# A change to a kernel

A Trainium2 kernel in raw Bass. Each change is traced through the code before it is run; then its result is given, and at the end why.

## The inputs

From the reference program:

~~~python
D_MODEL = 2048
BATCH = 1
SEQ = 256
DEPTH = 1
HEAD_DIM = 128
LRU_BLOCKS = 6
LRU_BD = 128
LRU_W = LRU_BLOCKS * LRU_BD
LRU_C = 8.0
CONV_W = 4
SWA_HEADS = 6
SWA_W = SWA_HEADS * HEAD_DIM
DILATED_PATTERNS = ((128, 1), (512, 4), (2048, 16))
SB_HEADS = 4
SB_W = SB_HEADS * HEAD_DIM
MIX_W = LRU_W + SWA_W + SB_W
IN_W = 2 * LRU_W + 3 * SWA_W + 3 * SB_W
Q_BLOCK = 128
REL_BUCKETS = 32
REL_MAX_DIST = 2048
PEER_HEADS = 8
PEER_NKEYS = 128
PEER_EXPERTS = PEER_NKEYS * PEER_NKEYS
PEER_DQ = 256
PEER_TOPK = 16
TOK_BLOCK = 128
NEG_INF = -1e30
EPS = 1e-6
kernel_name = "hybrid_lru_dilated_stickbreak_peer_block"
_drawn_inputs = setup_inputs
def setup_inputs(seed: int = 0) -> dict:
    key = jax.random.key(seed)
    ks = jax.random.split(key, 24)
    D = D_MODEL
    f32 = jnp.float32
    def nrm(k, shape, s):
        return jax.random.normal(k, shape, f32) * s
    u = jax.random.uniform(ks[13], (DEPTH, LRU_W), f32, minval=0.9, maxval=0.999)
    sig = u ** (1.0 / LRU_C)
    lam = jnp.log(sig) - jnp.log1p(-sig)
    return {
        "x": nrm(ks[0], (BATCH, SEQ, D), 1.0),
        "c": nrm(ks[1], (BATCH, D), 1.0),
        "w_mod": nrm(ks[2], (DEPTH, D, 6 * D), 0.5 * D ** -0.5),
        "b_mod": nrm(ks[3], (DEPTH, 6 * D), 0.02),
        "norm_mix": 1.0 + nrm(ks[4], (DEPTH, D), 0.02),
        "norm_ffn": 1.0 + nrm(ks[5], (DEPTH, D), 0.02),
        "w_in": nrm(ks[6], (DEPTH, D, IN_W), D ** -0.5),
        "conv_w": nrm(ks[7], (DEPTH, CONV_W, LRU_W), CONV_W ** -0.5),
        "conv_b": nrm(ks[8], (DEPTH, LRU_W), 0.02),
        "lru_w_rec": nrm(ks[9], (DEPTH, LRU_BLOCKS, LRU_BD, LRU_BD), LRU_BD ** -0.5),
        "lru_b_rec": nrm(ks[10], (DEPTH, LRU_W), 0.02),
        "lru_w_in": nrm(ks[11], (DEPTH, LRU_BLOCKS, LRU_BD, LRU_BD), LRU_BD ** -0.5),
        "lru_b_in": nrm(ks[12], (DEPTH, LRU_W), 0.02),
        "lru_lambda": lam,
        "rel_bias": nrm(ks[14], (REL_BUCKETS, SWA_HEADS), 0.1),
        "gnorm_lru": 1.0 + nrm(ks[15], (DEPTH, LRU_W), 0.02),
        "gnorm_swa": 1.0 + nrm(ks[16], (DEPTH, SWA_W), 0.02),
        "gnorm_sb": 1.0 + nrm(ks[17], (DEPTH, SB_W), 0.02),
        "w_out": nrm(ks[18], (DEPTH, MIX_W, D), MIX_W ** -0.5),
        "peer_wq": nrm(ks[19], (DEPTH, D, PEER_HEADS * PEER_DQ), D ** -0.5),
        "peer_subkeys": nrm(ks[20], (DEPTH, PEER_HEADS, 2, PEER_NKEYS, PEER_DQ // 2), (PEER_DQ // 2) ** -0.5),
        "peer_u": nrm(ks[21], (DEPTH, PEER_EXPERTS, D), D ** -0.5),
        "peer_v": nrm(ks[22], (DEPTH, PEER_EXPERTS, D), 1.0),
        "final_norm": 1.0 + nrm(ks[23], (D,), 0.02),
    }
def setup_inputs(seed=0):
    import zlib
    import numpy as np
    out = dict(_drawn_inputs(seed))
    spreads = {}
    factors = {'norm_mix': 3.73,
     'conv_b': 2.819,
     'lru_b_rec': 31.574,
     'lru_b_in': 24.613,
     'rel_bias': 3.337,
     'gnorm_lru': 96.27,
     'gnorm_swa': 99.625,
     'gnorm_sb': 124.255,
     'final_norm': 23.201,
     'norm_ffn': 18.718}
    for name, (base, spread) in spreads.items():
        noise = np.random.default_rng([zlib.crc32(name.encode()), seed]).standard_normal(out[name].shape)
        drawn = base * np.exp(spread * noise) if base else spread * noise
        out[name] = jnp.asarray(drawn.astype(out[name].dtype))
    for name, factor in factors.items():
        out[name] = (out[name] * factor).astype(out[name].dtype)
    return out
~~~

## The kernel

This version passes the check below. Parts that the changes do not touch are left out, as marked.

~~~python
from contextlib import ExitStack
import concourse.bass as bass
import numpy as np
from concourse import mybir
P = 128
F32 = mybir.dt.float32
F32R = mybir.dt.float32r
I32 = mybir.dt.int32
U32 = mybir.dt.uint32
ALU = mybir.AluOpType
ACT = mybir.ActivationFunctionType
AX = mybir.AxisListType
T = 256
TT = T // P
D = 2048
KD = D // P
EPS = 1e-6
LRU_N, SWA_H, SB_H = 6, 6, 4
CONV_W = 4
LRU_C = 8.0
HEAD_SCALE = 128.0 ** -0.5
PATTERNS = ((128, 1), (512, 4), (2048, 16))
BUCKETS, MAX_DIST = 32, 2048
NEG_INF = -1e30
TAKEN = -3.0e38
PEER_H, TOPK = 8, 16
HC = 2 * PEER_H
NB = 128
XA, QC, KC, VC, QB, KB, VB, GA, NZ = 0, 6, 10, 14, 18, 24, 30, 36, 42
N_OUT = NZ
N_WQ = N_OUT + KD
N_U = N_WQ + KD
W_RING = 4
N_SLAB = KD
M_G1 = 2 * KD
M_S2 = M_G1 + KD
M_C2 = M_S2 + KD
M_G2 = M_C2 + KD
M_ALL = M_G2 + KD
M_RING0 = 6
M_RING = 4
M_MID = 36
OUT_ORDER = (*range(12, 16), *range(0, 12))
LAST = 3
G2_RING = 2
N1 = 96
N0 = T - N1
PICKS = PEER_H * TOPK
EARLY = 20
HELD = 48
BATCH = 8
V_RING = 8
LAST_V = 4
GT = 4
SPREADS = N0 // GT
HOT_RING = 4
S0_DOTS = 30
Y_BANKS = tuple(range(2, 8))
assert HELD % BATCH == 0 and NB % BATCH == 0 and N0 % GT == 0
PAR = {}
_at = 0
for _name, _n in (("c", KD), ("norm_mix", KD), ("norm_ffn", KD), ("b_mod", 6 * KD),
                  ("conv_w", CONV_W * LRU_N), ("conv_b", LRU_N), ("b_rec", LRU_N), ("b_in", LRU_N),
                  ("lam", LRU_N), ("gnorm", LRU_N + SWA_H + SB_H)):
    PAR[_name] = (_at, _n)
    _at += _n
N_PAR = _at
CST = {"ident": (0, P), "iota": (P, P)}
N_CST = 2 * P
MIX = {"after": (0, P), "strict": (P, T), "bar": (P + T, T), "times": (P + 2 * T, T)}
N_MIX = P + 3 * T
N_SHIFT = T + P
class Steps:
    def __init__(self, engine, sem):
        self.engine, self.sem, self.n = engine, sem, 0
    def did(self, ins):
        ins.then_inc(self.sem, 1)
        self.n += 1
        return self.n
    def settle(self, n=None):
        self.engine.wait_ge(self.sem, self.n if n is None else n)
def hybrid_block(nc, xT, xrow, fnorm, par, cst, mixc, shifts, relb, wmod, wst, lruw, subk, utab, vtab, rel_dram, res_dram, silu_dram, gain_dram, out):
    ctx = ExitStack()
    with ctx:
        def sem(name):
            return ctx.enter_context(nc.semaphore(name))
        base = (nc.sbuf_base + 31) // 32 * 32
        size = (nc.sbuf_usable_end - base) // 4 - 8
        ctx.enter_context(nc.sbuf_tensor("slab", [P, size], F32))
        def at(name, kb, shape, dt=F32):
            assert kb * 256 + int(np.prod(shape)) <= size, name
            return nc.alloc_sbuf_tensor_at(name, [P, *shape], dt, offset=base + int(kb * 1024))
        par_sb = at("par_sb", 0, [N_PAR])
        cst_sb = at("cst_sb", 1, [N_CST])
        ones = at("ones", 2, [P])
        small = at("small", 2.5, [256])
        modv = at("modv", 3.5, [6, KD])
        coef = at("coef", 4, [2, KD])
        ms = at("ms", 4.25, [3, T])
        rstd = at("rstd", 7.25, [3, T])
        picks = at("picks", 10.25, [3, T])
        wraw = at("wraw", 13.5, [W_RING, KD, P])
        wlo = at("wlo", 13.5, [W_RING, KD, P], F32R)
        hid = at("hid", 45.5, [KD, T])
        h_lo = at("h_lo", 45.5, [KD, T], F32R)
        h32 = at("h32", 157.5, [KD, T])
        x0 = at("x0", 61.5, [KD, T])
        squares0 = at("squares0", 189.5, [KD, T])
        mod_first = at("mod_first", 77.5, [4, D])
        diag = at("diag", 205.5, [KD, P])
        relw = at("relw", 109.5, [SWA_H, P])
        rel_rows = at("rel_rows", 112.5, [SWA_H, N_SHIFT])
        shifts_sb = at("shifts_sb", 127.5, [N_SHIFT])
        relb_sb = at("relb_sb", 130, [SWA_H])
        z = at("z", 61.5, [GA, T])
        cx = at("cx", 97.5, [LRU_N, T])
        rg = at("rg", 103.5, [LRU_N, T])
        ig = at("ig", 109.5, [LRU_N, T])
        th = at("th", 115.5, [LRU_N, T])
        vs = at("vs", 121.5, [TT, SWA_H + SB_H, P])
        relbias = at("relbias", 131.5, [SWA_H, T])
        mix_sb = at("mix_sb", 145.5, [N_MIX])
        csil_row = at("csil_row", 149.5, [D])
        mod_ring = [at(f"mod_ring{i}", 157.5 + 8 * i, [D]) for i in range(M_RING)]
        lw = at("lw", 213.5, [2, LRU_N, P])
        zs0, zs1 = at("zs0", 205.5, [SB_H, T]), at("zs1", 209.5, [SB_H, P])
        e0, e1 = at("e0", 137.5, [SB_H, T]), at("e1", 211.5, [SB_H, P])
        sp0, sp1 = at("sp0", 141.5, [SB_H, T]), at("sp1", 189.5, [SB_H, P])
        yc = at("yc", 61.5 + QC, [SB_H, T])
        l1 = at("l1", 97.5, [SWA_H, T])
        l0 = at("l0", 109.5, [SWA_H, P])
        pt0 = at("pt0", 61.5 + QB, [SWA_H, T])
        pt1 = at("pt1", 61.5 + KB, [SWA_H, P])
        squares_a, squares_b = at("squares_a", 91.5, [LRU_N, T]), at("squares_b", 121.5, [SWA_H, T])
        squares_c = at("squares_c", 61.5 + VC, [SB_H, T])
        y_hi = at("y_hi", 189.5, [KD, T], F32R)
        y_lo = at("y_lo", 45.5, [LRU_N + SWA_H, T], F32R)
        yc_lo = at("yc_lo", 61.5 + KC, [SB_H, T], F32R)
        ohi = [at(f"ohi{i}", kb, [D], F32R) for i, kb in enumerate((137.5, 205.5, 97.5, 105.5))]
        g1row = at("g1row", 113.5, [D])
        x1 = at("x1", 77.5, [TT, D])
        row_tmp = at("row_tmp", 4.25, [2, 512])
        row_sq = at("row_sq", 8.25, [512])
        diag_root = at("diag_root", 10.25, [TT, P])
        h_hi = at("h_hi", 61.5, [KD, T], F32R)
        chi = at("chi", 173.5, [4, KD, P], F32R)
        qry = at("qry", 213.5, [4, T])
        eqs = at("eqs", 205.5, [PEER_H, T])
        k = 77.5
        score = at("score", k, [TT, HC, P]); k += 16
        left = at("left", k, [TT, HC, P]); k += 16
        cand = at("cand", k, [PEER_H, T]); k += 8
        cleft = at("cleft", k, [PEER_H, T]); k += 8
        subk_sb = at("subk_sb", k, [HC, P]); k += 8
        top_v = at("top_v", k, [TT, HC, TOPK]); k += 2
        top_i = at("top_i", k, [TT, HC, TOPK], U32); k += 2
        top_f = at("top_f", k, [TT, HC, TOPK]); k += 2
        best_i = at("best_i", k, [PEER_H, TOPK], I32); k += 0.5
        half_i = at("half_i", k, [PEER_H, TOPK], I32); k += 0.5
        half_f = at("half_f", k, [PEER_H, TOPK]); k += 0.5
        pick_t = at("pick_t", k, [TT, 3, PEER_H, TOPK]); k += 3
        assert k <= 157.5
        gidx = at("gidx", 4.25, [PICKS], I32)
        gate_row = at("gate_row", 4.75, [PICKS])
        dots = at("dots", 5.25, [PICKS])
        pact = at("pact", 5.75, [PICKS])
        gidx_f = at("gidx_f", 6.25, [PICKS])
        hrow = at("hrow", 173.5, [D])
        act_u = at("act_u", 45.5, [HELD, N0])
        hot_a = at("hot_a", 181.5, [HOT_RING, GT, P])
        hot_b = at("hot_b", 205.5, [HOT_RING, GT, P])
        p0 = at("p0", 77.5, [NB, N0])
        gat = [at(f"gat{i}", 189.5 + 8 * i, [D]) for i in range(3)]
        yacc = at("yacc", 181.5, [D])
        vmore = at("vmore", 45.5, [V_RING - W_RING, D])
        csil_back = at("csil_back", 157.5, [D])
        g2_ring = [at(f"g2_ring{i}", 165.5 + 8 * i, [D]) for i in range(G2_RING)]
        x2 = at("x2", 77.5, [TT, D])
        g2row = at("g2row", 93.5, [D])
        fnrow = at("fnrow", 101.5, [D])
        diag_g2 = at("diag_g2", 109.5, [KD, P])
        ysb = at("ysb", 117.5, [KD, T])
        xf = at("xf", 133.5, [D])
        def p0_free(kb):
            return -(-int((kb - 77.5) * 256) // N0)
        ps = ctx.enter_context(nc.psum_tensor("ps", [P, 8, 512], F32))
        def banks(b, *shape):
            n = int(np.prod(shape))
            flat = ps[:, b:b + (n + 511) // 512, :].rearrange("p a b -> p (a b)")[:, 0:n]
            names = "abcd"[:len(shape)]
            if len(shape) == 1:
                return flat
            return flat.rearrange(f"p ({' '.join(names)}) -> p {' '.join(names)}",
                                  **{names[i]: shape[i] for i in range(1, len(shape))})
        ps_w = [banks(0, T), banks(1, T)]
        ps_acc = [ps[:, c // 2, (c % 2) * T:(c % 2 + 1) * T] for c in range(N_SLAB)]
        ps_csil = banks(0, KD, P)
        ps_gates = banks(2, 2, LRU_N, T)
        ps_vt = [banks(2, 4, P), banks(3, 4, P), banks(4, 4, P)]
        ps_bz0, ps_bz1 = banks(4, SB_H, T), banks(6, SB_H, P)
        ps_bo = banks(2, SB_H, T)
        ps_l1, ps_l0 = banks(5, SWA_H, T), banks(3, SWA_H, P)
        ps_pt0, ps_pt1 = banks(3, SWA_H, P), banks(5, 2, SWA_H, P)
        ps_so = banks(2, SWA_H, T)
        ps_ssq = [banks(5, 2, T)[:, 0], banks(5, 2, T)[:, 1], banks(6, T)]
        ps_sc = [banks(2 + i, TT, P) for i in range(4)]
        ps_spread = [banks(4 + i, GT, P) for i in range(HOT_RING)]
        ps_y = [ps[:, Y_BANKS[kk // 3], (kk % 3) * N0:(kk % 3 + 1) * N0] for kk in range(KD)]
        ps_u = [ps[:, i, 0:N0] for i in range(2)]
        row_banks = ((0, 1, 6, 7), (2, 3, 4, 5))
        def spreads_of(b):
            return ((b - EARLY) * SPREADS // (HELD - EARLY), (b - EARLY + 1) * SPREADS // (HELD - EARLY))
        def pcol(name, i=0, n=None):
            a, w = PAR[name]
            return par_sb[:, a + i:a + i + (w - i if n is None else n)]
        def mixcol(name, i=0):
            a, w = MIX[name]
            return mix_sb[:, a + i:a + w]
        ident, iota = cst_sb[:, 0:P], cst_sb[:, P:2 * P]
        csil = small[:, 0:KD]
        tiny = [small[:, 32 + 8 * i:32 + 8 * i + LRU_N] for i in range(8)]
        decay = small[:, 96:96 + LRU_N]
        ndecay = small[:, 104:104 + LRU_N]
        stat = small[:, 112:112 + 4 * 8]
        scale1 = small[:, 144:144 + KD]
        mod_sum = small[:, 160:160 + M_ALL]
        row_sum, row_mean = small[:, 32:40], small[:, 40:42]
        row_sum2, row_mean2, unused = small[:, 48:56], small[:, 56:58], small[:, 60:61]
        vnat = vtab.rearrange("(p n) d -> p n d", n=NB)
        def mod_tile(m):
            if m < M_G1:
                slot = m % M_RING0
                return (mod_first[:, slot] if slot < 4 else mod_ring[slot - 4][:]), s_m0[slot], (m // M_RING0 + 1) * 16
            slot, turn = m % M_RING, (m - M_G1) // M_RING
            return mod_ring[slot][:], s_m[slot], (turn + 1) * 16
        def v_slot(m):
            j = m % V_RING
            return row_of(wraw, (N_U + j) % W_RING) if j < W_RING else vmore[:, j - W_RING]
        def gather_slot(g):
            n0 = S0_DOTS
            slot, turn = (g % 2, g // 2) if g < n0 else ((g - n0) % 3, (g - n0) // 3)
            if g >= n0 and slot < 2:
                turn += n0 // 2
            before = g - 2 if g < n0 + 2 else (None if g == n0 + 2 else g - 3)
            return slot, (turn + 1) * 16, (before if before is None or before >= 0 else None)
        def row_of(tensor, slot):
            return tensor[:, slot].rearrange("p k c -> p (k c)")
        def quarter(u):
            return slice(u * 512, (u + 1) * 512)
        def tile_of(tensor, i):
            return tensor[:, bass.ds(i, 1)].rearrange("p o t -> p (o t)")
        s_par, s_cst, s_mix, s_rel, s_lruw, s_subk, s_res = (sem(n) for n in (
            "par_loaded", "cst_loaded", "mix_loaded", "rel_loaded", "lru_weights_loaded", "subkeys_loaded", "res_loaded"))
        s_x = [sem(f"x_loaded{q}") for q in range(4)]
        s_w = [sem(f"w_loaded{i}") for i in range(W_RING)]
        s_m0 = [sem(f"first_mod_loaded{i}") for i in range(M_RING0)]
        s_m = [sem(f"mod_loaded{i}") for i in range(M_RING)]
        s_v = [sem(f"v_loaded{i}") for i in range(V_RING)]
        s_gat = [sem(f"rows_gathered{i}") for i in range(3)]
        s_spill, s_back = sem("x1_stored"), sem("x1_loaded")
        s_dve, s_act = sem("dve_steps"), sem("act_steps")
        s_ones, s_silu_e, s_lam = sem("ones_set"), sem("silu_exp"), sem("lambda_steps")
        s_sq, s_ssq, s_ms, s_root = sem("squared"), sem("square_sums"), sem("mean_squares"), sem("roots")
        s_coef, s_h = sem("coef_ready"), sem("h_lo_tiles")
        s_csd, s_csb = sem("silu_row_stored"), sem("silu_row_back")
        s_g1d, s_g1, s_g2d, s_g2, s_fn = (sem("g1_stored"), sem("g1_row_loaded"), sem("g2_stored"),
                                          sem("g2_row_loaded"), sem("final_norm_loaded"))
        s_mg2 = [sem(f"g2_mod_loaded{i}") for i in range(G2_RING)]
# ... lines 269 to 298 left out
        s_chi, s_clo = sem("chunk_hi_halves"), sem("chunk_lo_halves")
        s_vmm = sem("v_block_products")
        s_x2, s_o, s_st = sem("x2_quarters"), sem("out_rows"), sem("out_stored")
        block = ctx.enter_context(nc.Block())
        def stretch(engine, n0, n1, body, per=4):
            if n1 - n0 >= 2 * per:
                assert (n1 - n0) % per == 0
                with engine.Fori(0, (n1 - n0) // per) as i:
                    for j in range(per):
                        body((n0 + j) % per, i * per + (n0 + j), i, n0 + j)
            else:
                for n in range(n0, n1):
                    body(n % per, n, 0, n)
        def turns(i, n, ring, per=4):
            return i * (per // ring) + (n // ring + 1)
        @block.sync
        def _(sp):
# ... lines 316 to 321 left out
            def load_mod(m):
                tile, loaded, _ = mod_tile(m)
                sp.dma_start(tile, wmod[m]).then_inc(loaded, 16)
            def load_w(slot, n):
                sp.dma_start(wraw[:, slot], wst[bass.ds(n, 1)].rearrange("o p k c -> (o p) k c")).then_inc(s_w[slot], 16)
# ... lines 327 to 356 left out
            for m in range(NB):
# ... lines 358 to 361 left out
                else:
                    sp.wait_ge(s_vmm, m - V_RING + 1)
                sp.dma_start(v_slot(m), vnat[:, m, :]).then_inc(s_v[m % V_RING], 16)
            for half in range(2):
# ... lines 366 to 368 left out
                sp.wait_ge(s_o1, 2 * half + 2)
                sp.dma_start(out[:, 1, cols], xf[:, cols]).then_inc(s_st, 16)
            sp.wait_ge(s_st, 64)
        @block.tensor
        def _(pe):
            mm = nc.tensor.matmul
            flip = nc.tensor.transpose
            def three(dst, hi, lo, src_hi, src_lo, first, last):
                mm(dst, hi, src_hi, start=first, stop=False)
                mm(dst, hi, src_lo, start=False, stop=False)
                return mm(dst, lo, src_hi, start=False, stop=last)
            def chunk(j, n, i, k, src=hid, between=None, tiles=None, free=None, low=0):
                pe.wait_ge(s_wev, n - 1 if free is None else free)
                pe.wait_ge(s_w[j], turns(i, k, W_RING) * 16)
                for kk in range(KD):
                    if tiles:
                        pe.wait_ge(tiles[0], tiles[1] + kk + 1)
                    r = mm(ps_w[k % 2][:, 0:T - low], wraw[:, j, kk, :], src[:, kk, low:T], start=(kk == 0), stop=(kk == KD - 1))
                    if kk == KD - 1:
                        r.then_inc(s_wmm, 1)
                    if between:
                        between(kk)
            def sum_squares(dst, sq, tiles):
                for i, kk in enumerate(tiles):
                    r = mm(dst, ones[:], sq[:, kk, :], start=(i == 0), stop=(i == len(tiles) - 1))
                r.then_inc(s_ssq, 1)
# ... lines 395 to 422 left out
            def turn_values(first, rounds):
                for g, (z0, h0) in enumerate(rounds):
                    for i in range(4):
                        tt, h = first[g][i]
                        r = flip(ps_vt[g][:, i, :], z[:, z0 + h, tt * P:(tt + 1) * P], ident)
                    r.then_inc(s_vt, 1)
            pe.wait_ge(s_wev, 18)
# ... lines 430 to 495 left out
            def out_ready(s):
                pe.wait_ge(s_olo, s + 1)
                pe.wait_ge(s_ylo, max(1, s - 2))
            def out_quarter(s, h, u):
                k_, rows = OUT_ORDER[s], slice(h * P, (h + 1) * P)
                yh, yl = y_hi[:, k_, rows], (y_lo[:, k_, rows] if k_ < 12 else yc_lo[:, k_ - 12, rows])
                wh = ohi[s % W_RING][:, quarter(u)]
                wl = row_of(wlo, (N_OUT + s) % W_RING)[:, quarter(u)]
                dst = banks(row_banks[h][u], 512)
                mm(dst, yh, wh, start=(s == 0), stop=False, skip_group_check=True)
                mm(dst, yh, wl, start=False, stop=False, skip_group_check=True)
                return mm(dst, yl, wh, start=False, stop=(s == KD - 1), skip_group_check=True)
# ... lines 508 to 551 left out
            def scores(hc):
                pe.wait_ge(s_wev, N_WQ + hc + 1)
                if hc >= 4:
                    pe.wait_ge(s_scr, hc - 3)
                for tt in range(TT):
                    r = mm(ps_sc[hc % 4][:, tt, :], qry[:, hc % 4, tt * P:(tt + 1) * P], subk_sb[:, hc, :],
                           start=True, stop=True)
                r.then_inc(s_sc, 1)
            def split_chunk(hc):
                n = N_WQ + hc
                if hc == 2:
                    pe.wait_ge(s_h, KD)
                pe.wait_ge(s_wev, n - 1)
                pe.wait_ge(s_clo, hc - 1)
                for kk in range(KD):
                    r = three(ps_w[n % 2], chi[:, (hc - 2) % 4, kk, :], wlo[:, n % W_RING, kk, :], h_hi[:, kk, :],
                              h_lo[:, kk, :], kk == 0, kk == KD - 1)
                r.then_inc(s_wmm, 1)
# ... lines 570 to 577 left out
            def u_chunk(j, n, i, k):
                chunk(j, n, i, k, src=h32, low=N1)
            def turn_picks(tt):
                pe.wait_ge(s_pk, tt + 1)
                for i in range(3):
                    r = flip(ps_spread[tt][:, i, :], pick_t[:, tt, i].rearrange("p h k -> p (h k)"), ident)
                r.then_inc(s_pkt, 1)
            u_chunk(N_U % 4, N_U, 0, N_U)
# ... lines 586 to 588 left out
            for b in range(4):
                for i in range(4):
                    r = flip(ps[:, 4 + b, i * P:(i + 1) * P], h32[:, 4 * b + i, 0:P], ident)
                r.then_inc(s_hps, 1)
            for b in range(2, EARLY):
                u_chunk((N_U + b) % 4, N_U + b, 0, N_U + b)
                if b == EARLY - 7:
                    pe.wait_ge(s_hrow, 4)
                    turn_picks(0)
            turn_picks(1)
            pe.wait_ge(s_pkr, 2)
            def spread(n):
                r_ = n % HOT_RING
                pe.wait_ge(s_hot, n + 1)
                if n >= HOT_RING:
                    pe.wait_ge(s_gev, n - HOT_RING + 1)
                for t in range(GT):
                    r = mm(ps_spread[r_][:, t, :], hot_a[:, r_, t, :], hot_b[:, r_, t, :], start=True, stop=True)
                r.then_inc(s_gmm, 1)
            for b in range(EARLY, HELD):
                lo, hi = spreads_of(b)
                def between(kk):
                    if kk == KD // 2 - 1:
                        spread(lo)
                    if kk == KD - 1 and hi - lo > 1:
                        spread(lo + 1)
                chunk((N_U + b) % 4, N_U + b, 0, N_U + b, src=h32, low=N1, between=between)
            stretch(pe, N_U + HELD, N_U + NB, u_chunk)
            def v_ready(m):
                pe.wait_ge(s_v[m % V_RING], (m // V_RING + 1) * 16)
                pe.wait_ge(s_p0, m // BATCH + 1)
            def v_tile(m, kk):
                return mm(ps_y[kk], v_slot(m)[:, kk * P:(kk + 1) * P], p0[:, m, :], start=(m == 0 and kk % 3 == 0),
                          stop=(m == NB - 1), skip_group_check=True)
            pe.wait_ge(s_gev, SPREADS)
            for m in range(NB - LAST_V):
                v_ready(m)
                for kk in range(KD):
                    r = v_tile(m, kk)
                r.then_inc(s_vmm, 1)
            def y_rows(u):
                pe.wait_ge(s_ysb, min(6, (4 * u + 3) // 3 + 1))
                for h in range(TT):
                    for i in range(4):
                        r = mm(ps[:, 2 * u + h, i * P:(i + 1) * P], ysb[:, 4 * u + i, h * P:(h + 1) * P],
                               diag_g2[:, 4 * u + i, :], start=True, stop=True)
                    r.then_inc(s_yrow, 1)
# ... lines 636 to 652 left out
        def _(act):
            A = nc.scalar.activation
# ... lines 655 to 665 left out
            def root(n, means):
                act.wait_ge(s_ms, n)
                A(means, means, ACT.Sqrt).then_inc(s_root, 1)
# ... lines 669 to 671 left out
            def load_w(slot, n):
                act.dma_start(wraw[:, slot], wst[bass.ds(n, 1)].rearrange("o p k c -> (o p) k c")).then_inc(s_w[slot], 16)
            def multiplied(j, n, i, k):
                act.wait_ge(s_wmm, n + 1)
                load_w(j, n + 4)
# ... lines 677 to 691 left out
            def evac(j, n, i, k):
                multiplied(j, n, i, k)
                A(tile_of(z, n if k < GA else n - GA), ps_w[k % 2], ACT.Copy).then_inc(s_wev, 1)
            stretch(act, 16, 18, evac)
            def values(first, m):
                for g in range(m):
                    act.wait_ge(s_vt, first + g + 1)
                    if first == 0:
                        A(vs[:, g, SWA_H:], ps_vt[g], ACT.Copy).then_inc(s_vev, 1)
                    elif g == 0:
                        A(vs[:, 0, 0:4], ps_vt[0], ACT.Copy).then_inc(s_vev, 1)
                    elif g == 1:
                        own.did(A(vs[:, 0, 4:6], ps_vt[1][:, 0:2], ACT.Copy))
                        A(vs[:, 1, 0:2], ps_vt[1][:, 2:4], ACT.Copy).then_inc(s_vev, 1)
                    else:
                        A(vs[:, 1, 2:6], ps_vt[2], ACT.Copy).then_inc(s_vev, 1)
# ... lines 708 to 763 left out
            def out_hi(s):
                slot = (N_OUT + s) % W_RING
                act.wait_ge(s_w[slot], turns(0, N_OUT + s, W_RING) * 16)
                A(ohi[s % W_RING][:], row_of(wraw, slot), ACT.Copy).then_inc(s_ohi, 1)
            def tile_hi(k_):
                act.wait_ge(s_y, k_ + 2)
                A(y_hi[:, k_], hid[:, k_], ACT.Copy).then_inc(s_yhi, 1)
            out_hi(0)
            stretch(act, 41, 42, evac)
            out_hi(1)
            act.wait_ge(s_wev, NZ)
            A(z[:, 0:LRU_N], z[:, 0:LRU_N], ACT.Gelu_apprx_tanh).then_inc(s_gelu, 1)
            out_hi(2)
            act.wait_ge(s_yb, 1)
            A(squares_b[:], hid[:, 6:12], ACT.Square).then_inc(s_sq, 1)
            act.wait_ge(s_ya, 1)
            A(squares_a[:], hid[:, 0:6], ACT.Square).then_inc(s_sq, 1)
            root(3, ms[:, 0:2, :])
            out_hi(3)
            for s in range(KD - LAST):
                multiplied((N_OUT + s) % W_RING, N_OUT + s, 0, N_OUT + s)
                if s < 2:
                    for k_ in range(6 * s, 6 * s + 6):
                        tile_hi(k_)
                if s:
                    out_hi(s + 3)
            def square_row(tile, sums, ready, q, done=0, col=None):
                col = q if col is None else col
                act.wait_ge(ready, q + 1)
                if done + q:
                    act.wait_ge(s_sqk, done + q)
                A(row_sq[:], tile, ACT.Square, accum_out=sums[:, col:col + 1]).then_inc(s_sqk, 1)
            for q in range(5):
                square_row(x1[:, q // 4, quarter(q % 4)], row_sum, s_x1, q)
            root(4, row_mean[:, 0:1])
            for q in range(5, 8):
                square_row(x1[:, q // 4, quarter(q % 4)], row_sum, s_x1, q)
            act.wait_ge(s_modv, 2)
            act.wait_ge(s_coef, KD + 1)
            def h_tiles(h):
                for b in range(4):
                    act.wait_ge(s_xt, 4 * h + b + 1)
                    for i in range(4):
                        kk = 4 * b + i
                        r = A(h32[:, kk, h * P:(h + 1) * P], ps[:, row_banks[h][b], i * P:(i + 1) * P], ACT.Identity,
                              bias=modv[:, 3, kk:kk + 1], scale=coef[:, 1, kk:kk + 1])
                        if h:
                            r.then_inc(s_wev, 1)
            root(5, row_mean[:, 1:2])
            h_tiles(0)
            h_tiles(1)
            for kk in range(KD):
                act.wait_ge(s_wev, N_OUT + kk + 1)
                A(h_hi[:, kk, :], h32[:, kk, :], ACT.Copy).then_inc(s_hhi, 1)
            def score_out(hc):
                act.wait_ge(s_sc, hc + 1)
                if hc == 0:
                    act.wait_ge(s_spill, 16)
                A(score[:, :, hc, :], ps_sc[hc % 4], ACT.Copy).then_inc(s_scr, 1)
            def chunk_hi(hc):
                slot = (N_WQ + hc) % W_RING
                act.wait_ge(s_w[slot], turns(0, N_WQ + hc, W_RING) * 16)
                A(chi[:, (hc - 2) % 4], wraw[:, slot], ACT.Copy).then_inc(s_chi, 1)
            chunk_hi(2)
            for hc in range(HC):
                multiplied((N_WQ + hc) % 4, N_WQ + hc, 0, N_WQ + hc)
                if hc >= 4:
                    act.wait_ge(s_sc, hc - 3)
                A(qry[:, hc % 4, :], ps_w[hc % 2], ACT.Copy).then_inc(s_wev, 1)
                if hc:
                    score_out(hc - 1)
                if hc + 3 < HC:
                    chunk_hi(hc + 3)
            def gelu(b):
                if b >= HELD and b % BATCH == 0:
                    act.wait_ge(s_p0, (b - HELD) // BATCH + 1)
                act.wait_ge(s_wmm, N_U + b + 1)
                A(act_u[:, b % HELD, :], ps_u[b % 2], ACT.Gelu_apprx_tanh).then_inc(s_wev, 1)
            gelu(0)
            score_out(HC - 1)
            gelu(1)
            for b in range(4):
                act.wait_ge(s_hps, b + 1)
                A(hrow[:, quarter(b)], banks(4 + b, 512), ACT.Copy).then_inc(s_hrow, 1)
            def picks_out(tt):
                act.wait_ge(s_pkt, tt + 1)
                A(picks[:, :, tt * P:(tt + 1) * P], ps_spread[tt][:, 0:3], ACT.Copy).then_inc(s_pkr, 1)
            for b in range(2, EARLY):
                gelu(b)
                if b == EARLY - 7:
                    picks_out(0)
                if b in (8, 15):
                    tt = b // 9
                    act.wait_ge(s_gx, tt + 1)
                    A(pick_t[:, tt, 2], pick_t[:, tt, 2], ACT.Exp).then_inc(s_ge, 1)
            picks_out(1)
            def gates_out(n):
                act.wait_ge(s_gmm, n + 1)
                A(p0[:, :, n * GT:(n + 1) * GT], ps_spread[n % HOT_RING].rearrange("p t b -> p b t"),
                  ACT.Copy).then_inc(s_gev, 1)
            for b in range(EARLY, HELD):
                lo, hi = spreads_of(b)
                gates_out(lo)
                gelu(b)
                if hi - lo > 1:
                    gates_out(lo + 1)
            def row_gelu(c):
                act.wait_ge(s_used, (c + 1) * (PICKS // 2))
                cols = slice(c * (PICKS // 2), (c + 1) * (PICKS // 2))
                A(pact[0:N1, cols], dots[0:N1, cols], ACT.Gelu_apprx_tanh).then_inc(s_pact, 1)
            for b in range(HELD, NB):
                gelu(b)
                if b == NB - 3 * BATCH - 1:
                    row_gelu(0)
            row_gelu(1)
            own.did(A(unused, ones[:, 0:1], ACT.Sqrt))
            act.wait_ge(s_csd, 16)
            act.wait_ge(s_wmm, N_U + NB)
            act.dma_start(csil_back[:], silu_dram.to_broadcast([P, D])).then_inc(s_csb, 16)
            for m in range(KD):
                if m >= G2_RING:
                    act.wait_ge(s_modacc, M_G2 + m - G2_RING + 1)
                act.dma_start(g2_ring[m % G2_RING][:], wmod[M_G2 + m]).then_inc(s_mg2[m % G2_RING], 16)
            act.wait_ge(s_vmm, p0_free(109.5))
            act.dma_start(x2[:], res_dram).then_inc(s_back, 16)
            act.dma_start(fnrow[:], fnorm.to_broadcast([P, D])).then_inc(s_fn, 16)
            act.wait_ge(s_modv, 4)
            act.dma_start(gain_dram[1:2].rearrange("o (k p) -> p (o k)", p=P), modv[:, 5, :],
                          allow_slow_non_contiguous=True).then_inc(s_g2d, 16)
            act.wait_ge(s_g2d, 16)
            act.dma_start(g2row[:], gain_dram[1:2].to_broadcast([P, D])).then_inc(s_g2, 16)
            def y_out(j):
                n = min(3, KD - 3 * j)
                act.wait_ge(s_ybank, j + 1)
                A(ysb[:, 3 * j:3 * j + n, N1:T], ps[:, Y_BANKS[j], 0:n * N0].rearrange("p (k t) -> p k t", t=N0),
                  ACT.Copy).then_inc(s_ysb, 1)
            def squares_of(u):
                for h in range(TT):
                    square_row(x2[:, h, quarter(u)], row_sum2, s_x2, 2 * u + h, done=4 * TT, col=4 * h + u)
            act.wait_ge(s_yzero, 1)
            for j in range(4):
                y_out(j)
            squares_of(0)
            y_out(4)
            y_out(5)
            for u in range(1, 4):
                squares_of(u)
            root(6, row_mean2)
            act.wait_ge(s_rstd2, 1)
            for u in range(4):
                act.wait_ge(s_xf, u + 1)
                A(xf[:, quarter(u)], xf[:, quarter(u)], ACT.Copy, scale=row_mean2[:, 1:2]).then_inc(s_o1, 1)
        @block.vector
        def _(dve):
            V = nc.vector
            own = Steps(dve, s_dve)
            def mean_root(srcs, sums, n, row=0, between=None, each=None):
                dve.wait_ge(s_ssq, sums)
                for i, (src, width) in enumerate(srcs):
                    r = V.tensor_scalar(ms[:, row + i, :], src, 1.0 / width, EPS, ALU.mult, ALU.add)
                    if i < len(srcs) - 1:
                        own.did(r)
                own.settle()
                r.then_inc(s_ms, 1)
                if between:
                    between()
                dve.wait_ge(s_root, n)
                for i in range(len(srcs)):
                    own.did(V.reciprocal(rstd[:, row + i, :], ms[:, row + i, :]))
                    own.settle()
                    if each:
                        each(i)
            def row_root(sums, means, h, first):
                dve.wait_ge(s_sqk, first + 4 * h + 4)
                m_ = means[:, h:h + 1]
                own.did(V.tensor_reduce(m_, sums[:, 4 * h:4 * h + 4], AX.X, ALU.add)); own.settle()
                V.tensor_scalar(m_, m_, 1.0 / D, EPS, ALU.mult, ALU.add).then_inc(s_ms, 1)
            def row_rstd(means, h, n):
                dve.wait_ge(s_root, n)
                m_ = means[:, h:h + 1]
                own.did(V.reciprocal(m_, m_)); own.settle()
# ... lines 945 to 953 left out
            def add_mods(m0, m1):
                for m in range(m0, m1):
                    tile, loaded, count = mod_tile(m)
                    dve.wait_ge(loaded, count)
                    V.scalar_tensor_tensor(tile, tile, 1.0, csil_row[:], ALU.mult, ALU.mult,
                                           accum_out=mod_sum[:, m:m + 1]).then_inc(s_modacc, 1)
            def part_done(part, m0):
                dve.wait_ge(s_modacc, m0 + KD)
                V.tensor_tensor(modv[:, part, :], mod_sum[:, m0:m0 + KD], pcol("b_mod", part * KD, KD),
                                ALU.add).then_inc(s_modv, 1)
# ... lines 964 to 979 left out
            def h_lower(hi):
                for kk in range(KD):
                    dve.wait_ge(s_hhi, kk + 1)
                    V.tensor_tensor(h_lo[:, kk, :], h32[:, kk, :], hi[:, kk, :].bitcast(F32),
                                    ALU.subtract).then_inc(s_h, 1)
# ... lines 985 to 1018 left out
            def strict(w):
                return mixcol("strict")[:, 0:w].unsqueeze(1).to_broadcast([P, SB_H, w])
# ... lines 1021 to 1054 left out
            def swa_shift(i, l, src, width):
                dve.wait_ge(s_sl, i + 1)
                V.scalar_tensor_tensor(l[:], src, HEAD_SCALE, relbias[:, :, T - width:T], ALU.mult,
                                       ALU.add).then_inc(s_slr, 1)
                dve.wait_ge(s_slr, i + 1)
                top = stat[:, 8 * i:8 * i + SWA_H]
                own.did(V.tensor_reduce(top, l[:], AX.X, ALU.max)); own.settle()
                V.tensor_tensor(l[:], l[:], top.unsqueeze(2).to_broadcast([P, SWA_H, width]),
                                ALU.subtract).then_inc(s_sm, 1)
            def swa_probs(i, l, width):
                dve.wait_ge(s_se, i + 1)
                times = mixcol("times", T - width).unsqueeze(1).to_broadcast([P, SWA_H, width])
                own.did(V.tensor_tensor(l[:], l[:], times, ALU.mult)); own.settle()
                tot = stat[:, 16 + 8 * i:16 + 8 * i + SWA_H]
                own.did(V.tensor_reduce(tot, l[:], AX.X, ALU.add)); own.settle()
                own.did(V.reciprocal(tot, tot)); own.settle()
                V.tensor_tensor(l[:], l[:], tot.unsqueeze(2).to_broadcast([P, SWA_H, width]), ALU.mult).then_inc(s_sp, 1)
# ... lines 1072 to 1089 left out
            def out_lo(s):
                slot = (N_OUT + s) % W_RING
                dve.wait_ge(s_ohi, s + 1)
                V.tensor_tensor(row_of(wlo, slot), row_of(wraw, slot), ohi[s % W_RING][:].bitcast(F32),
                                ALU.subtract).then_inc(s_olo, 1)
# ... lines 1095 to 1101 left out
            def y_tiles(mixer):
                for kk in range(*((0, 6), (6, 12))[mixer]):
                    V.scalar_tensor_tensor(hid[:, kk, :], hid[:, kk, :], pcol("gnorm", kk, 1), rstd[:, mixer, :],
                                           ALU.mult, ALU.mult).then_inc(s_y, 1)
                if mixer == 0:
                    out_lo(3)
# ... lines 1108 to 1120 left out
            def root_diagonal(h):
                row_rstd(row_mean, h, 4 + h)
                V.tensor_scalar(diag_root[:, h, :], ident, row_mean[:, h:h + 1], None, ALU.mult).then_inc(s_droot, 1)
# ... lines 1124 to 1151 left out
            def chunk_lo(hc):
                slot = (N_WQ + hc) % W_RING
                dve.wait_ge(s_chi, hc - 1)
                V.tensor_tensor(wlo[:, slot], wraw[:, slot], chi[:, (hc - 2) % 4].bitcast(F32),
                                ALU.subtract).then_inc(s_clo, 1)
            chunk_lo(2)
            for hc in range(HC):
                if hc + 3 < HC:
                    chunk_lo(hc + 3)
                dve.wait_ge(s_scr, hc + 1)
                top16([(top_v[:, tt, hc], top_i[:, tt, hc], score[:, tt, hc], left[:, tt, hc]) for tt in range(TT)])
            own.settle()
            own.did(V.tensor_copy(top_f[:], top_i[:]))
# ... lines 1165 to 1168 left out
            iota4 = iota[:, 0:TOPK].unsqueeze(1).unsqueeze(1).to_broadcast(quad)
            for tt in range(TT):
                tv = top_v[:, tt].rearrange("p (h c) k -> p h c k", c=2)
                tf = top_f[:, tt].rearrange("p (h c) k -> p h c k", c=2)
                gate = pick_t[:, tt, 2]
                own.did(V.tensor_tensor(c4, tv[:, :, 0].unsqueeze(3).to_broadcast(quad),
                                        tv[:, :, 1].unsqueeze(2).to_broadcast(quad), ALU.add))
# ... lines 1176 to 1181 left out
                for c in range(2):
# ... lines 1183 to 1189 left out
                    own.did(V.tensor_tensor(e4, e4, tf[:, :, c].unsqueeze(2).to_broadcast(quad), ALU.mult)); own.settle()
                    own.did(V.tensor_reduce(pick_t[:, tt, c], e4, AX.X, ALU.add)); own.settle()
                dve.wait_ge(s_ge, tt + 1)
                tot = stat[:, 8:8 + PEER_H]
                own.did(V.tensor_reduce(tot, gate, AX.X, ALU.add)); own.settle()
                own.did(V.reciprocal(tot, tot)); own.settle()
                V.tensor_tensor(gate, gate, tot.unsqueeze(2).to_broadcast(tri), ALU.mult).then_inc(s_pk, 1)
                if tt == 0:
                    first, second, weight = (pick_t[:, 0, c].rearrange("p h k -> p (h k)") for c in range(3))
                    own.did(V.scalar_tensor_tensor(gidx_f[:], first, float(NB), second, ALU.mult, ALU.add)); own.settle()
                    V.tensor_copy(gidx[:], gidx_f[:]).then_inc(s_gidx, 1)
                    dve.wait_ge(s_pk, 1)
                    own.did(V.tensor_copy(gate_row[:], weight))
            dve.wait_ge(s_pkr, 2)
            own.settle()
            def one_hots(n):
                r_ = n % HOT_RING
                if n >= HOT_RING:
                    dve.wait_ge(s_gmm, n - HOT_RING + 1)
                t0 = N1 + n * GT
                V.tensor_tensor(hot_a[:, r_], iota.unsqueeze(1).to_broadcast([P, GT, P]),
                                picks[:, 0, t0:t0 + GT].unsqueeze(2).to_broadcast([P, GT, P]), ALU.is_equal)
                for t in range(GT):
                    b, g = (picks[:, i, t0 + t:t0 + t + 1] for i in (1, 2))
                    r = V.tensor_scalar(hot_b[:, r_, t, :], iota, b, g, ALU.is_equal, ALU.mult)
                r.then_inc(s_hot, 1)
            def dot(k):
                slot, count, _ = gather_slot(k)
                if k == 0:
                    dve.wait_ge(s_hrow, 4)
                dve.wait_ge(s_gat[slot], count)
                V.scalar_tensor_tensor(gat[slot][0:N1], gat[slot][0:N1], 1.0, hrow[0:N1], ALU.mult, ALU.mult,
                                       accum_out=dots[0:N1, k:k + 1]).then_inc(s_used, 1)
            def row_weights(c):
                cols = slice(c * (PICKS // 2), (c + 1) * (PICKS // 2))
                dve.wait_ge(s_pact, c + 1)
                own.did(V.tensor_tensor(pact[0:N1, cols], pact[0:N1, cols], gate_row[0:N1, cols], ALU.mult)); own.settle()
            def add_row(k):
                g = PICKS + k
                slot, count, _ = gather_slot(g)
                dve.wait_ge(s_gat[slot], count)
                if k:
                    dve.wait_ge(s_used, g)
                V.scalar_tensor_tensor(yacc[0:N1], gat[slot][0:N1], pact[0:N1, k:k + 1], yacc[0:N1], ALU.mult,
                                       ALU.add).then_inc(s_used, 1)
            def weights(i):
                dve.wait_ge(s_wev, N_U + (i + 1) * BATCH)
                blocks, held = slice(i * BATCH, (i + 1) * BATCH), i * BATCH % HELD
                V.tensor_tensor(p0[:, blocks, :], act_u[:, held:held + BATCH, :], p0[:, blocks, :], ALU.mult).then_inc(s_p0, 1)
            done = 0
            for n in range(SPREADS):
                one_hots(n)
                while done < (n + 1) * S0_DOTS // SPREADS:
                    dot(done)
                    done += 1
            dve.wait_ge(s_gev, SPREADS)
            for i in range(NB // BATCH):
                if i < HELD // BATCH:
                    until = S0_DOTS + 2 * (i + 1)
                else:
                    n0, steps = S0_DOTS + 2 * (HELD // BATCH), (NB - HELD) // BATCH
                    until = n0 + (PICKS - n0) * (i - HELD // BATCH + 1) // steps
                if i < HELD // BATCH:
                    weights(i)
                while done < until:
                    dot(done)
                    done += 1
                if i >= HELD // BATCH:
                    weights(i)
            def add_g2(m):
                slot, turn = m % G2_RING, m // G2_RING
                if m == 0:
                    dve.wait_ge(s_csb, 16)
                dve.wait_ge(s_mg2[slot], (turn + 1) * 16)
                V.scalar_tensor_tensor(g2_ring[slot][:], g2_ring[slot][:], 1.0, csil_back[:], ALU.mult, ALU.mult,
                                       accum_out=mod_sum[:, M_G2 + m:M_G2 + m + 1]).then_inc(s_modacc, 1)
            own.did(V.memset(yacc[:], 0.0)); own.settle()
            row_weights(0)
            row_weights(1)
            for k in range(PICKS):
                add_row(k)
                if k % 6 == 5 and k // 6 < KD:
                    add_g2(k // 6)
                if k == 6 * KD:
                    part_done(5, M_G2)
                    dve.wait_ge(s_modv, 4)
                    dve.wait_ge(s_vmm, p0_free(141.5))
                    V.tensor_tensor(diag_g2[:], ident.unsqueeze(1).to_broadcast([P, KD, P]),
                                    modv[:, 5, :].unsqueeze(2).to_broadcast([P, KD, P]), ALU.mult).then_inc(s_dg2, 1)
                    V.memset(ysb[:, :, 0:N1], 0.0).then_inc(s_yzero, 1)
            dve.wait_ge(s_used, 2 * PICKS)
            dve.wait_ge(s_g2, 16)
            dve.wait_ge(s_back, 16)
            dve.wait_ge(s_fn, 16)
            own.did(V.tensor_tensor(yacc[:], yacc[:], g2row[:], ALU.mult)); own.settle()
            own.did(V.tensor_tensor(x2[:, 0], x2[:, 0], yacc[:], ALU.add)); own.settle()
            for u in range(4):
                for h in range(TT):
                    dve.wait_ge(s_yrow, 2 * u + h + 1)
                    V.tensor_tensor(x2[:, h, quarter(u)], x2[:, h, quarter(u)], banks(2 * u + h, 512), ALU.add).then_inc(s_x2, 1)
                dve.wait_ge(s_x2, 2 * u + 2)
                V.tensor_tensor(xf[:, quarter(u)], x2[:, 1, quarter(u)], fnrow[:, quarter(u)], ALU.mult).then_inc(s_xf, 1)
            dve.wait_ge(s_sqk, 8 * TT)
            own.did(V.tensor_reduce(row_mean2, row_sum2.rearrange("p (h u) -> p h u", u=4), AX.X, ALU.add)); own.settle()
            V.tensor_scalar(row_mean2, row_mean2, 1.0 / D, EPS, ALU.mult, ALU.add).then_inc(s_ms, 1)
            dve.wait_ge(s_root, 6)
            V.reciprocal(row_mean2, row_mean2).then_inc(s_rstd2, 1)
            dve.wait_ge(s_rstd2, 1)
            for u in range(4):
                V.scalar_tensor_tensor(x2[:, 0, quarter(u)], x2[:, 0, quarter(u)], row_mean2[:, 0:1], fnrow[:, quarter(u)],
                                       ALU.mult, ALU.mult).then_inc(s_o, 1)
        @block.gpsimd
        def _(pool):
            pool.wait_ge(s_relrow, 1)
            pool.wait_ge(s_wmm, N_SLAB - 1)
            pool.dma_start(rel_dram.rearrange("h (p e) -> p h e", p=P), rel_rows[:]).then_inc(s_reld, 16)
            pool.wait_ge(s_reld, 16)
            pool.dma_start(relbias[:], rel_dram[:, P - 1:P - 1 + P * (N_SHIFT - 1)].rearrange(
                "h (p e) -> p h e", p=P)[:, :, 0:T]).then_inc(s_relt, 16)
            pool.dma_start(silu_dram, csil_row[0:1, :]).then_inc(s_csd, 16)
            pool.wait_ge(s_modv, 1)
            pool.dma_start(gain_dram[0:1].rearrange("o (k p) -> p (o k)", p=P), modv[:, 2, :],
                           allow_slow_non_contiguous=True).then_inc(s_g1d, 16)
            pool.wait_ge(s_g1d, 16)
            pool.wait_ge(s_ya, 1)
            pool.dma_start(g1row[:], gain_dram[0:1].to_broadcast([P, D])).then_inc(s_g1, 16)
            pool.wait_ge(s_wmm, N_U)
            pool.wait_ge(s_gidx, 1)
            for g in range(2 * PICKS):
                slot, _, held = gather_slot(g)
                if g == S0_DOTS + 2:
                    pool.wait_ge(s_gmm, SPREADS)
                elif held is not None:
                    pool.wait_ge(s_used, held + 1)
                k = g % PICKS
                pool.indirect_dma_start(out=gat[slot][0:N1], out_offset=None, in_=utab if g < PICKS else vtab,
                                        in_offset=bass.IndirectOffsetOnAxis(ap=gidx[0:N1, k:k + 1], axis=0)).then_inc(s_gat[slot], 16)
def t5_bucket(dist):
    exact = BUCKETS // 2
    large = exact + (np.log(np.maximum(dist, 1) / exact) / np.log(MAX_DIST / exact) * (BUCKETS - exact)).astype(np.int32)
    return np.where(dist < exact, dist, np.minimum(large, BUCKETS - 1))
def constants():
    p = np.arange(P)[:, None]
    cst = np.zeros((P, N_CST + N_MIX), np.float32)
    def put(name, value):
        a, w = CST[name] if name in CST else (N_CST + MIX[name][0], MIX[name][1])
        cst[:, a:a + w] = value
    put("ident", np.eye(P))
    put("iota", np.arange(P)[None, :])
    put("after", p > np.arange(P)[None, :])
    put("strict", p < np.arange(T)[None, :])
    dist = p + P - np.arange(T)[None, :]
    times = sum(((dist >= 0) & (dist % d == 0) & (dist <= w)).astype(np.float32) for w, d in PATTERNS)
    put("times", times)
    put("bar", np.where(times > 0, 0.0, NEG_INF))
    dist = T - 1 - np.arange(N_SHIFT)
    shifts = ((t5_bucket(np.maximum(dist, 0))[None, :] == np.arange(BUCKETS)[:, None]) & (dist >= 0)[None, :])
    return cst[:, :N_CST], cst[:, N_CST:], shifts.astype(np.float32)
def kernel(x, c, w_mod, b_mod, norm_mix, norm_ffn, w_in, conv_w, conv_b, lru_w_rec, lru_b_rec, lru_w_in, lru_b_in,
           lru_lambda, rel_bias, gnorm_lru, gnorm_swa, gnorm_sb, w_out, peer_wq, peer_subkeys, peer_u, peer_v,
           final_norm):
    import concourse.bacc as bacc
    from concourse.bass_utils import run_bass_kernel_spmd
    A = np.asarray
    def cols(v):
        return A(v).reshape(-1, P).T
    par = np.concatenate([cols(c), cols(norm_mix), cols(norm_ffn), cols(b_mod), cols(conv_w),
                          cols(conv_b), cols(lru_b_rec), cols(lru_b_in), cols(lru_lambda), cols(gnorm_lru),
                          cols(gnorm_swa), cols(gnorm_sb)], axis=1)
    cst, mixc, shifts = constants()
    def chunks(w):
        return A(w).reshape(KD, P, -1, P).transpose(2, 1, 0, 3)
# ... lines 1362 to 1387 left out
    aps = {k: nc.dram_tensor(k, v.shape, mybir.dt.from_np(v.dtype), kind="ExternalInput").ap() for k, v in arrays.items()}
    rel = nc.dram_tensor("rel_dram", (SWA_H, P * N_SHIFT), F32, kind="Internal").ap()
    kept = nc.dram_tensor("x1_dram", (P, TT, D), F32, kind="Internal").ap()
    silu = nc.dram_tensor("silu_dram", (1, D), F32, kind="Internal").ap()
    gain = nc.dram_tensor("gain_dram", (2, D), F32, kind="Internal").ap()
    out = nc.dram_tensor("out", (P, TT, D), F32, kind="ExternalOutput").ap()
# ... lines 1394 to 1398 left out
~~~

## The check

Each version is built for the chip and then run in the instruction-level simulator with its race detector on. The run must end, and the outputs must be finite and agree with the reference within bounds. A version can fail by a data race, a semaphore race, a deadlock, NaN or inf, wrong values, a read of memory that it has not written, or a refusal by the build. The simulator fills memory that was never written with NaN and refuses most reads of bytes that still belong to an earlier tile. The race detector takes semaphore waits and drains, with what follows from them, as order. Queue order serves between TensorE's matmuls and transposes, except in the row-tile case below; on another engine it does not order a compute instruction's write after an earlier compute instruction's read, whatever the distance. It also counts as data races, when nothing orders them, two engines on one PSUM bank and 32-partition quadrant, reads included; two matmuls from different row tiles of one tiling mode into one bank and quadrant; and two Pool instructions in which different Q7 cores both read or both write the same 16 partitions, the cores being counted from each operand's start partition. A wait on an engine's compute instruction covers its earlier compute instructions. Most reads of SBUF or PSUM bytes last written under another tensor's name are refused, padding included.

## Change 1, to the kernel above

~~~diff
--- before.py
+++ after.py
@@ -43,10 +43,10 @@
 OUT_ORDER = (*range(12, 16), *range(0, 12))
 LAST = 3
 G2_RING = 2
-N1 = 96
+N1 = 128
 N0 = T - N1
 PICKS = PEER_H * TOPK
-EARLY = 20
+EARLY = 24
 HELD = 48
 BATCH = 8
 V_RING = 8
@@ -180,7 +180,7 @@
         fnrow = at("fnrow", 101.5, [D])
         diag_g2 = at("diag_g2", 109.5, [KD, P])
         ysb = at("ysb", 117.5, [KD, T])
-        xf = at("xf", 133.5, [D])
+        xf = at("xf", 141.5, [D])
         def p0_free(kb):
             return -(-int((kb - 77.5) * 256) // N0)
         ps = ctx.enter_context(nc.psum_tensor("ps", [P, 8, 512], F32))
@@ -852,8 +852,8 @@
                 gelu(b)
                 if b == EARLY - 7:
                     picks_out(0)
-                if b in (8, 15):
-                    tt = b // 9
+                if b in (10, 19):
+                    tt = b // 11
                     act.wait_ge(s_gx, tt + 1)
                     A(pick_t[:, tt, 2], pick_t[:, tt, 2], ACT.Exp).then_inc(s_ge, 1)
             picks_out(1)
@@ -1273,7 +1273,7 @@
                 if k == 6 * KD:
                     part_done(5, M_G2)
                     dve.wait_ge(s_modv, 4)
-                    dve.wait_ge(s_vmm, p0_free(141.5))
+                    dve.wait_ge(s_vmm, p0_free(133.5))
                     V.tensor_tensor(diag_g2[:], ident.unsqueeze(1).to_broadcast([P, KD, P]),
                                     modv[:, 5, :].unsqueeze(2).to_broadcast([P, KD, P]), ALU.mult).then_inc(s_dg2, 1)
                     V.memset(ysb[:, :, 0:N1], 0.0).then_inc(s_yzero, 1)
~~~

### Trace

1. Hunks, in order.
 - Constants: `N1` 96 to 128, so `N0` 160 to 128 and `SPREADS` 40 to 32; `EARLY` 20 to 24. Touches `act_u`, `p0`, `ps_u`, `ps_y`, `hot_*`, gathers, `yacc`, `spreads_of`, `p0_free`.
 - `xf` moves from 133.5 to 141.5.
 - The Exp of the gates moves to b = 10 and 19 with `tt = b // 11`.
 - `diag_g2`/`ysb` wait on `p0_free(133.5)`.

2. Sizes. `act_u` is 48·128·4 = 24 KiB, 45.5 to 69.5. `p0` is 128·128·4 = 64 KiB, 77.5 to 141.5, 0.5 KiB per block. `ps_y` uses at most 3·128 = 384 of 512 columns in each bank; `ps_u` uses 128. The three outputs sharing a bank stay disjoint, and `start=(m == 0 and kk % 3 == 0)` is still the first matmul in its bank, so the one clearing precedes the others, as the Trainium skill's page on PSUM requires.

3. Spreads. b=24: lo 0, hi 32//24 = 1. b=26: 2 and 4. b=35: 14 and 16. b=47: 736//24 = 30 and 32. No block holds more than two, and both PE and ACT handle `lo` and `lo + 1`; the total is 32. `one_hots` takes t0 = 128 + 4n, last 252, ending at 256. `spread(n)` waits `s_gev` n-3, incremented by gates of n-4, which ACT issues in an earlier block: for n=15 that is gate 11, in block 32, before PE's block 35. No cycle there.

4. Could the later picks deadlock? ACT b=10: `gelu(10)`, waits `s_gx` 1, Exp gives `s_ge` 1. DVE then gives `s_pk` 1. PE at b=17 waits `s_pk` 1 and `s_hrow` 4 (hrow came before b=2 on ACT), flips and raises `s_pkt`; ACT at b=17 takes `picks_out(0)`. At b=19, 19//11 = 1: ACT waits `s_gx` 2, needing only DVE's second half, which follows `s_pk` 1 and `s_gidx`. PE meanwhile halts at chunk 22 for `gelu(20)`; DVE does not need it. `turn_picks(1)` then gets `s_pk` 2. The increment of `s_gx` is left out, but both waits only come later than before. The chain advances.

5. Dots and gathers. `(n + 1) * S0_DOTS // SPREADS` at n=0 is 0, n=15 is 15, n=31 is 30, so thirty dots as `gather_slot` assumes. Gather 32 first enters `gat[2]`, over `hot_b`; it waits `s_gmm` SPREADS = 32, the exact total of PE's increments. Is any row written beyond what was safe at 96? `gat[slot][0:N1]` now covers 128 partitions; gat[0] and gat[1] lie over `chi`, whose PE reads end with `pool.wait_ge(s_wmm, N_U)`. `gidx` holds all 128 first-half tokens, since it comes from `pick_t[:, 0]`; `hrow` is flipped from `h32[..., 0:P]`, also 128 rows. Nothing unwritten is read.

6. Gates over old score buffers: `p0` now reaches 141.5, covering half a KiB of `pick_t` (141 to 144). Gate 0 waits `s_gmm` 1, behind `s_hot` 1, behind DVE's `own.settle()` and `s_pkr` 2, behind both flips. Readers are finished.

7. Tail releases. `p0_free(109.5)` = 32·256/128 = 64; blocks 0 to 63 end at 109.5, where `fnrow` ends. `p0_free(133.5)` = 56·256/128 = 112; `ysb` ends at 117.5 + 16 = 133.5. Is 112 reachable? The printed loop raises `s_vmm` to 124, and those blocks wait only for values, `s_p0` and `s_gev`; all `weights` precede the row adds on DVE. The last four blocks read 139.5 to 141.5, untouched by either buffer.

8. Does `xf` at 141.5 to 149.5 hit something live? `p0` ends exactly at 141.5 and `csil_row` begins at 149.5. Beneath it are `pick_t`, `mix_sb` and part of `ohi[0]`. The first `xf` write follows `s_yrow`, a late PE increment covering PE's reads; ACT's Exp on `pick_t` was met by `s_ge` and later ACT steps by `s_wev`. Output reads go through `s_o1`. Closed.

9. Token split in the result. Matrix rows land in `ysb[..., 128:256]`, zeros in 0:128; both together fill `ysb`. `y_rows` h=0 adds zero and `yacc`, full over 128 rows, supplies it; h=1 gets the matrix result, where `yacc` does not enter. The `s_ysb` thresholds 2, 3, 4, 6 depend on three tiles per bank, unchanged.

10. `vmore` (45.5 to 77.5) over `act_u`: the release lines are left out. At 128 columns, slot 0 covers held blocks 0–15 (needs `s_p0` 14), slot 1 blocks 16–31 (needs 16), slot 2 blocks 32–47 (needs 12), slot 3 none. At 160 columns the needs were 14, 16, 16, with slot 3 covering blocks 38–47 (12). None grows, so old thresholds would still suffice.

11. Weighing: no fault found. The riskiest new access is the `ysb` memset beside live `p0` blocks, closed by `dve.wait_ge(s_vmm, p0_free(133.5))` = 112. Left-out release and tail lines remain a small risk. The forecast is a pass.

Verdict before the run: it passes the check (chance of passing: 90 in 100).

### Result

The version passed the check. It also gave the right result on a Trainium2 chip.

## Why change 1 passed

A near version deadlocked:

~~~text
DeadlockException: Deadlock detected!
simulate(): machine quiescent with 7 timeline(s) still parked — deadlock:
  The program has branches, so an instruction said to be still to come may never run.
  Core 0: DVE is stuck at I-9192 (TensorTensor, kernel.py:1277): v_block_products (Sem239) is 124 and must be >= 128. Everything found on this core that adds to it has run; PE I-6252 (Matmult, kernel.py:621) is the last in program order.
[cut]
~~~

From that version to this one:

~~~diff
--- before.py
+++ after.py
@@ -181,5 +181,5 @@
         diag_g2 = at("diag_g2", 109.5, [KD, P])
         ysb = at("ysb", 117.5, [KD, T])
-        xf = at("xf", 133.5, [D])
+        xf = at("xf", 141.5, [D])
         def p0_free(kb):
             return -(-int((kb - 77.5) * 256) // N0)
@@ -1274,5 +1274,5 @@
                     part_done(5, M_G2)
                     dve.wait_ge(s_modv, 4)
-                    dve.wait_ge(s_vmm, p0_free(141.5))
+                    dve.wait_ge(s_vmm, p0_free(133.5))
                     V.tensor_tensor(diag_g2[:], ident.unsqueeze(1).to_broadcast([P, KD, P]),
                                     modv[:, 5, :].unsqueeze(2).to_broadcast([P, KD, P]), ALU.mult).then_inc(s_dg2, 1)
~~~

The riskiest place is the release of `diag_g2` and `ysb`. They lie over `p0` at 109.5 to 133.5, and DVE waits there on `s_vmm`. The printed loop `for m in range(NB - LAST_V)` raises `s_vmm` to 124 at most.

With `N0` = 128 a `p0` block takes 0.5 KiB, so `p0_free(133.5)` is 56·256/128 = 112. That is reachable, and it frees everything both buffers cover. Blocks 124 to 127 lie at 139.5 to 141.5, clear of them.

The near version kept `p0_free(141.5)`, which becomes 64·256/128 = 128. Its message says exactly that: `v_block_products` "is 124 and must be >= 128", with every instruction that adds to it already run. DVE is stuck at a TensorTensor, which is the `diag_g2` write.

In the kernel before the change the same line gave 64·256/160, rounded up to 103, which protected it. `xf` at 133.5 ended at 141.5, which fits the old argument. Moved to 141.5, it lies clear of `p0`, and its first write comes after `s_yrow` anyway.

The deciding rule comes from the code and the message: a wait must not exceed the total of its semaphore's increments.

The trace in hindsight. The forecast was right. Step 7 decided it: it recomputed 112, set it against the 124 increments, and placed the last four blocks outside both buffers. The near version's message confirms the 124.

Recounted: 32 spreads, gate 11 in block 32, 30 dots, gather 32 into `gat[2]`, releases at 64 and 112, and the `vmore` needs of 14, 16 and 12. Step 8's list of what lies beneath `xf` is incomplete: `sp0` (141.5 to 145.5) is missing, though it is also long finished.

Step 4 rests on the left-out increment of `s_gx`, and step 10 on the left-out release lines of `vmore`. The pass settles both doubts for this version.

To carry over. When a block size changes, recompute each wait threshold derived from it and compare it with the total number of increments, here 124 because the last `LAST_V` blocks do not count. Then check that the threshold still covers every byte that it releases.
